# A change to a kernel

A Trainium2 kernel in Tile for eight cores. Each change is traced through the code before it is run; then its result is given, and at the end why.

## The inputs

From the reference program:

~~~python
D_MODEL = 2048
BATCH = 1
SEQ = 256
DEPTH = 1
N_META = 16
GRID_W = 64
C_HY = 1024
HY_ORDER = 2
HY_EMB = 33
HY_HID = 64
SHORT_K = 3
C_FN = 1024
FN_GROUPS = 4
C_NA = 1024
NA_HEADS = 16
NA_HEAD_DIM = C_NA // NA_HEADS
NA_KH_MAX = 8
NA_KW = 16
NA_QB = 16
NA_KU = 32
N_BRANCH = 3
EPS = 1e-6
NEG_INF = -1e30
SPLIT_SIZES = ((HY_ORDER + 1) * C_HY, C_HY, C_FN, C_FN, 3 * C_NA, C_NA, N_BRANCH * D_MODEL)
N_IN = sum(SPLIT_SIZES)
kernel_name = 'hybrid_hyena_fnet_natten_encoder'
_drawn_inputs = setup_float32
def setup_float32(seed: int = 0) -> dict:
    key = jax.random.key(0)
    ks = jax.random.split(key, 24)
    def nrm(k, shape, std):
        return std * jax.random.normal(k, shape, jnp.float32)
    L = SEQ + N_META
    decay0 = jnp.linspace(math.log(1e-2) / 1.5, math.log(1e-2) / 0.3, C_HY, dtype=jnp.float32)
    return {
        'x': nrm(ks[0], (BATCH, SEQ, D_MODEL), 1.0),
        'meta_tokens': nrm(ks[1], (N_META, D_MODEL), 1.0),
        'norm_g': 1.0 + nrm(ks[2], (DEPTH, D_MODEL), 0.02),
        'w_in': nrm(ks[3], (DEPTH, D_MODEL, N_IN), D_MODEL ** -0.5),
        'hy_conv_w': nrm(ks[4], (DEPTH, SHORT_K, (HY_ORDER + 1) * C_HY), SHORT_K ** -0.5),
        'hy_conv_b': nrm(ks[5], (DEPTH, (HY_ORDER + 1) * C_HY), 0.02),
        'hy_flt_w1': nrm(ks[6], (DEPTH, HY_EMB, HY_HID), HY_EMB ** -0.5),
        'hy_flt_b1': nrm(ks[7], (DEPTH, HY_HID), 0.1),
        'hy_flt_w2': nrm(ks[8], (DEPTH, HY_HID, HY_HID), HY_HID ** -0.5),
        'hy_flt_b2': nrm(ks[9], (DEPTH, HY_HID), 0.1),
        'hy_flt_w3': nrm(ks[10], (DEPTH, HY_HID, HY_HID), HY_HID ** -0.5),
        'hy_flt_b3': nrm(ks[11], (DEPTH, HY_HID), 0.1),
        'hy_flt_w4': nrm(ks[12], (DEPTH, HY_HID, HY_ORDER * 2 * C_HY), 0.5 * L ** -0.5),
        'hy_flt_freq': 1.0 + nrm(ks[13], (DEPTH, HY_HID), 0.1),
        'hy_decay': jnp.broadcast_to(decay0, (DEPTH, HY_ORDER, 2, C_HY)) + nrm(ks[14], (DEPTH, HY_ORDER, 2, C_HY), 0.1),
        'hy_skip': nrm(ks[15], (DEPTH, HY_ORDER, C_HY), 0.5),
        'na_rpb': nrm(ks[16], (DEPTH, NA_HEADS, 2 * NA_KH_MAX - 1, 2 * NA_KW - 1), 0.1),
        'na_meta_bias': nrm(ks[17], (DEPTH, NA_HEADS, N_META), 0.1),
        'w_branch_a': nrm(ks[18], (DEPTH, C_HY, D_MODEL), C_HY ** -0.5),
        'w_branch_b': nrm(ks[19], (DEPTH, C_FN, D_MODEL), C_FN ** -0.5),
        'w_branch_c': nrm(ks[20], (DEPTH, C_NA, D_MODEL), C_NA ** -0.5),
        'w_out': nrm(ks[21], (DEPTH, D_MODEL, D_MODEL), D_MODEL ** -0.5),
        'final_g': 1.0 + nrm(ks[22], (D_MODEL,), 0.02),
    }
def setup_float32(seed=0):
    import zlib
    import numpy as np
    out = dict(_drawn_inputs(seed))
    spreads = {}
    factors = {'norm_g': 4.802,
     'hy_conv_b': 3.776,
     'na_rpb': 50.936,
     'na_meta_bias': 173.157,
     'final_g': 22.656}
    for name, (base, spread) in spreads.items():
        noise = np.random.default_rng([zlib.crc32(name.encode()), seed]).standard_normal(out[name].shape)
        drawn = base * np.exp(spread * noise) if base else spread * noise
        out[name] = jnp.asarray(drawn.astype(out[name].dtype))
    for name, factor in factors.items():
        out[name] = (out[name] * factor).astype(out[name].dtype)
    return out
def setup_inputs():
    return {k: jnp.asarray(v).astype(jnp.bfloat16) for k, v in setup_float32(0).items()}
~~~

## The kernel

This version passes the check below. Parts that the changes do not touch are left out, as marked.

~~~python
import math
import ml_dtypes
import numpy as np
from concourse import bass, mybir
from concourse.replica_groups import get_cc_xor_peer_info
BF = mybir.dt.bfloat16
F32 = mybir.dt.float32
ACT = mybir.ActivationFunctionType
ALU = mybir.AluOpType
AX = mybir.AxisListType
L = 272
NM = 16
P = 128
ALL = ("core_a", "core_b", "hbm")
def input_shard_spec():
    return {
        "hy_decay": (None, None, None, ALL),
        "hy_skip": (None, None, ALL),
        "na_rpb": (None, ALL, None, None),
        "na_meta_bias": (None, ALL, None),
        "w_branch_a": (None, None, ALL),
        "w_branch_b": (None, None, ALL),
        "w_branch_c": (None, None, ALL),
        "w_out": (None, None, ALL),
        "final_g": (ALL,),
    }
def _bf(a):
    return np.ascontiguousarray(a.astype(np.float32).astype(ml_dtypes.bfloat16))
def _constants():
# ... lines 30 to 32 left out
    fwd = np.stack([np.cos(ang), -np.sin(ang)], axis=1)
    inv = np.stack([np.cos(ang).T / L, -np.sin(ang).T / L], axis=1)
    a2 = 2 * np.pi * pos[:, None] * pos[None, NM:] / L
    seqm = np.stack([np.cos(a2), -np.sin(a2)], axis=1)
    c = np.arange(256, dtype=np.float64)
    ac = 2 * np.pi * c[:, None] * c[None, :] / 256
    s = 0.25 / math.sqrt(L * 256)
    chm = np.stack([np.cos(ac), np.sin(ac)], axis=1) * s
    chm = np.stack([chm[:, :, 0:128], np.roll(chm[:, :, 128:256], 128, axis=0)], axis=0).reshape(2, 256, 256)
    f32 = np.float32
    t = np.linspace(0.0, 1.0, L, dtype=f32)
    bands = 16
    w = (2.0 * math.pi * np.arange(L, dtype=f32) / L)[:, None]
    f = np.linspace(1e-4, bands - 1, bands, dtype=f32)[None, :]
    feats = np.concatenate([t[:, None], np.cos(f * w), -np.sin(f * w)], axis=-1).T
    negt = np.zeros((128, 3), f32)
    for k in range(3):
        n = min(128, L - k * 128)
# ... lines 51 to 55 left out
    mask = np.where(ok, 0.0, -1e30)
    mask = np.concatenate([mask[::-1], mask[::-1]], axis=0)
    flip = np.zeros((128, 128))
    for b in (0, 64):
        flip[b + np.arange(64), b + 63 - np.arange(64)] = 1.0
    def main(m):
        n = m.shape[2]
        return _bf(m[:256].reshape(2, 128, 2, n).transpose(1, 0, 2, 3).reshape(128, 4, n))
    three = {}
    for n, m in (("fwd", fwd), ("inv", inv), ("seqm", seqm)):
        three[n] = main(m)
        three[n + "_t"] = _bf(m[256:])
    blk = _bf(np.arange(128)[:, None] // 8 == np.arange(16)[None, :])
    blk8 = _bf(np.arange(128)[:, None] // 8 == np.arange(128)[None, :] // 8)
    fpad = np.zeros((128, L), f32)
    fpad[:33] = feats
    early = np.concatenate([np.concatenate([negt, np.zeros((128, 1), f32)], 1).view(ml_dtypes.bfloat16),
                            _bf(np.eye(128)), _bf(mask), _bf(flip)], axis=1)
    feat = np.concatenate([_bf(fpad), blk, blk8], axis=1)
    return dict(three, chm=_bf(chm), early=np.ascontiguousarray(early).view(f32), feat=feat)
def kernel(tc, ins, outs):
    nc = tc.nc
    C = {k: nc.inline_tensor(v, name="cst_" + k) for k, v in _constants().items()}
    pid = nc.sync.partition_id()
    pidp = nc.gpsimd.partition_id()
    out = outs[0]
    win = ins["w_in"].rearrange("o (k p) n -> p (o k) n", p=128)
    groups = [list(range(8))]
    E = mybir.EngineType
    with (
        tc.sbuf_pool(name="sb", bufs=1) as sb,
        tc.sbuf_pool(name="wk", bufs=2) as wk,
        tc.psum_pool(name="pz", bufs=3) as pz,
        tc.psum_pool(name="pt", bufs=2) as pt,
        tc.psum_pool(name="pm", bufs=3) as pm,
        tc.manual_schedule(engines={E.SP, E.Pool, E.PE}),
    ):
        def T(shape, name, dt=BF, tag=None):
            return sb.tile(list(shape), dt, name=name, tag=tag or name)
        mm = nc.tensor.matmul
# ... lines 96 to 117 left out
        wz = {}
        def loadw(key, col, n):
            if key not in wz:
                wz[key] = T((128, 16, n), "wz_" + key, tag="xtok" if key == "mb" else None)
            nc.sync.dma_start(out=wz[key][:], in_=win[:, :, bass.ds(col, n)])
        wz["ma"] = T((128, 16, 256), "wz_ma")
        for a, b in ((0, 4), (4, 8), (8, 16)):
            nc.sync.dma_start(out=wz["ma"][:, a:b, :], in_=win[:, a:b, bass.ds(pid * 256 + 10240, 256)])
        nc.sync.dma_start(out=feat[:], in_=C["feat"][:, :])
        nc.sync.dma_start(out=xm[0:16, :], in_=ins["meta_tokens"][:, :])
        xmq = T((128, 256), "xmq")
        nc.sync.dma_start(out=xmq[:], in_=ins["meta_tokens"].rearrange("t (q c) -> (t q) c", q=8))
        w2 = T((64, 64), "w2")
        nc.sync.dma_start(out=w2[:], in_=ins["hy_flt_w2"][0, :, :])
        w3 = T((64, 64), "w3")
        nc.sync.dma_start(out=w3[:], in_=ins["hy_flt_w3"][0, :, :])
        loadw("mc", pid * 256 + 10240 + 4096, 256)
        loadw("u", pid * 128, 128)
        xT = T((128, 16, L), "xT")
        xTs = T((128, 16, L), "xTs")
        ys = {b: T((128, 256), "ys_" + b) for b in "abc"}
        yg = {b: T((128, 8, 256), "yg_" + b) for b in "abc"}
        ms = [T((128, 256), "ms0"), T((128, 128), "ms1"), T((128, 128), "ms2")]
        mg = [T((128, 8, 256), "mg0"), T((128, 8, 128), "mg1"), T((128, 8, 128), "mg2")]
        fT = [T((128, 384), "fT%d" % i) for i in range(2)]
        hs = [T((128, 130), "hs0", F32), T((128, 66), "hs1", F32), T((128, 66), "hs2", F32)]
        hg0 = T((128, 8, 130), "hg0", F32)
        hg1 = T((128, 2, 8, 66), "hg1", F32)
        recvs = [t[:] for t in (yg["a"], yg["b"], yg["c"], *mg, hg0)] + [fT[1][:, 0:L]] + [hg1[:, i] for i in range(2)]
        with tc.collective(replica_groups=groups, shared_outs=recvs, sems=10) as cc:
            def gather(dst, src, i):
                inc = cc.remote_dma_broadcast_einops(dst, src, remote_sem=cc.sems[i], repeat="R p f -> S p R f")
                cc.wait_inc(cc.sems[i], inc, acquire=[dst])
            w1 = T((33, 64), "w1")
            nc.gpsimd.dma_start(out=w1[:], in_=ins["hy_flt_w1"][0, :, :])
            for i, n in enumerate(("hy_flt_b1", "hy_flt_b2", "hy_flt_b3", "hy_flt_freq")):
                nc.gpsimd.dma_start(out=sm[i:1 + i, 0:64], in_=ins[n][:, :])
            fwd = T((128, 3, 2, 384), "fwd")
            inv = T((128, 3, 2, 384), "inv")
            seqm = T((128, 3, 2, 256), "seqm")
            def pad(t):
                nc.gpsimd.memset(t[:, 0:2, :, 272:384], 0.0)
                nc.gpsimd.memset(t[:, 2, :, :], 0.0)
            mhalf = T((128, 2), "mhalf", F32)
            nc.vector.memset(mhalf[:], -0.5)
            ones = T((128, 128), "ones")
            nc.vector.memset(ones[:], 1.0)
            blkf = T((128, 128), "blkf", F32)
            eighth = T((128, 128), "eighth")
# ... lines 167 to 171 left out
            pwarm = pt.tile([128, 256], F32, name="pwarm", tag="tp")
            def warm(n):
                for _ in range(n):
                    mm(pwarm[:], zt[:, 0:128], zt[:], start=True, stop=True)
            junk = xTs[:].rearrange("p k t -> p (k t)")
            msq = T((128, 3), "msq", F32)
# ... lines 178 to 180 left out
            with tc.manual_schedule(engines={E.DVE, E.Activation}):
                warm(15)
                pgx = pt.tile([128, 128], BF, name="pgx", tag="tp")
                nc.scalar.activation(junk[:, 1024:2048], x2[:, 0, 1024:2048], ACT.Square, accum_out=ssq[:, 1:2])
                for t in range(2):
                    for h in range(2):
                        p = pm.tile([128, 8, 128], BF, name="ptx", tag="mx")
# ... lines 188 to 193 left out
                        if h == 0:
                            for q in range(0, 8, 8 - 4 * t):
                                e = q + 8 - 4 * t
                                nc.vector.tensor_tensor(
                                    xT[:, q:e, lo:lo + 128], p[:, q:e, :],
                                    gT[:, q:e].unsqueeze(2).broadcast_to([128, e - q, 128]), ALU.mult)
                        else:
                            for i in range(8):
                                nc.scalar.activation(xT[:, 8 + i, lo:lo + 128], p[:, i, :], ACT.Copy, scale=gT[:, 8 + i:9 + i])
                nc.vector.scalar_tensor_tensor(
                    junk[:, 0:1024], x2[:, 0, 0:1024], 1.0, x2[:, 0, 0:1024], ALU.mult, ALU.mult, accum_out=ssq[:, 0:1])
# ... lines 205 to 207 left out
                MAGIC = 12582912.0
                sins = []
                us_ = {}
                def sine_in(i, w, h_in):
                    ph = pm.tile([64, L], F32, name="ph", tag="mx")
                    mm(ph[:], w[:], h_in, start=True, stop=True)
                    u_ = T((64, L), "mlp_u%d" % i, F32, tag="mlp_u")
                    nc.scalar.activation(u_[:], ph[:], ACT.Identity, bias=fqb[:, i:1 + i], scale=fq[:])
                    us_[i] = u_
                def sine_mod(i):
                    u_ = us_[i]
                    r_ = T((64, L), "mlp_r%d" % i, F32, tag="mlp_r")
                    nc.vector.tensor_scalar(r_[:], u_[:], MAGIC, MAGIC, ALU.add, ALU.subtract)
                    nc.vector.tensor_tensor(u_[:], u_[:], r_[:], ALU.subtract)
                def sine_out(i, h_out):
                    sins.append(nc.scalar.activation(h_out, us_[i][:], ACT.Sin, scale=6.2831845))
                hh = [wk.tile([64, L], BF, name="mlp_h") for _ in range(2)]
                xres = T((128, 2, 256), "xres")
                nc.gpsimd.tensor_copy(xres[:], x2[:, :, bass.ds(pidp * 256, 256)])
                pad(fwd)
                h3 = T((64, 384), "h3")
                nc.gpsimd.memset(h3[:, 272:384], 0.0)
                pad(inv)
                nc.gpsimd.memset(seqm[:, 2, :, :], 0.0)
                pads = {}
                for n in ("upad", "x1pad", "vT"):
                    pads[n] = T((128, 384), n)
                    nc.gpsimd.memset(pads[n][:, 272:384], 0.0)
                qz = T((128, 2, 256), "qz")
                nc.gpsimd.memset(qz[:], 0.0)
                Vz = T((128, 2, 3, 128), "Vz")
                nc.gpsimd.memset(Vz[:], 0.0)
                pes = T((128, 4, 384), "pes")
                nc.gpsimd.memset(pes[:, :, 272:384], 0.0)
                for i in range(2):
                    nc.gpsimd.memset(fT[i][:, 272:384], 0.0)
                def load3(dst, name, n):
                    nc.sync.dma_start(out=dst[:, 0:2, :, 0:n].rearrange("p k c j -> p (k c) j"), in_=C[name][:, :, :])
                    nc.sync.dma_start(out=dst[0:16, 2, :, 0:n], in_=C[name + "_t"][:, :, :])
                cv = T((12, 128), "cv")
                nc.sync.dma_start(
                    out=cv[0:9, :],
                    in_=ins["hy_conv_w"].rearrange("o t (b c) -> (o t b) c", c=1024)[:, bass.ds(pid * 128, 128)])
                nc.sync.dma_start(
                    out=cv[9:12, :],
                    in_=ins["hy_conv_b"].rearrange("o (b c) -> (o b) c", c=1024)[:, bass.ds(pid * 128, 128)])
                loadw("x1", pid * 128 + 1024, 128)
                w4 = T((64, 4, 128), "w4")
                nc.sync.dma_start(
                    out=w4[:],
                    in_=ins["hy_flt_w4"].rearrange("o h (q c) -> (o h) q c", c=1024)[:, :, bass.ds(pid * 128, 128)])
                dec = T((128, 512), "dec")
                nc.sync.dma_start(
                    out=dec[:], in_=ins["hy_decay"].rearrange("a o d c -> a (o d c)")[0, :].partition_broadcast(128))
                skip = T((1, 256), "skip")
                nc.sync.dma_start(out=skip[:], in_=ins["hy_skip"].rearrange("a o c -> a (o c)"))
                loadw("fn", pid * 128 + 4096, 128)
                load3(fwd, "fwd", 272)
                loadw("x2", pid * 128 + 2048, 128)
                load3(inv, "inv", 272)
                loadw("hg", pid * 128 + 3072, 128)
                loadw("q", pid * 128 + 6144, 128)
                loadw("k", pid * 128 + 7168, 128)
                rpt = T((128, 2, 256), "rpt")
                for h in range(2):
                    for lo in range(2):
                        nc.sync.dma_start(
                            out=rpt[64 * lo:64 * lo + 64, h, :],
                            in_=bass.AP(ins["na_rpb"], h * 465 + (5 - lo) * 31 - 48, [[1, 64], [1, 256]]))
                mbt = T((128, 2, 16), "mbt")
                nc.sync.dma_start(
                    out=mbt[:].rearrange("p h m -> p (h m)"),
                    in_=ins["na_meta_bias"].rearrange("a h m -> a (h m)")[0, :].partition_broadcast(128))
                loadw("v", pid * 128 + 8192, 128)
                loadw("ng", pid * 128 + 9216, 128)
                load3(seqm, "seqm", 256)
                chm = T((128, 2, 256), "chm")
                nc.sync.dma_start(out=chm[:], in_=C["chm"].rearrange("h (k p) n -> h p k n", p=128)[bass.ds(pid % 2, 1), :, :, :].rearrange("h p k n -> (h p) k n"))
                loadw("fg", pid * 128 + 5120, 128)
                loadw("mb", pid * 256 + 10240 + 2048, 256)
                wac = T((128, 16, 256), "wb_ac", tag="xT")
                wb = {"a": wac[:, 0:8], "c": wac[:, 8:16], "b": T((128, 8, 256), "wb_b", tag="xm")}
                for b in "acb":
                    nc.sync.dma_start(out=wb[b][:, :, :], in_=ins["w_branch_" + b].rearrange("o (k p) n -> p (o k) n", p=128))
                def zhalf(p, key, c0, lo, h, src=xTs):
                    for i in range(8 * h, 8 * h + 8):
                        mm(p[:, lo:L], wz[key][:, i, c0:c0 + 128], src[:, i, lo:L], start=(i == 0), stop=(i == 15))
                def zproj(key, c0=0, lo=0, between=None):
                    p = pz.tile([128, L], F32, name="pzt", tag="z")
                    zhalf(p, key, c0, lo, 0)
                    if between:
                        between()
                    zhalf(p, key, c0, lo, 1)
                    return p
                tg = {}
                def gate(p, b, m):
                    t = T((128, 256), "tg_%s%d" % (b, m))
                    nc.scalar.activation(t[:], p[:, 16:L], ACT.Tanh, scale=0.5)
                    tg[b, m] = t
                def merge_gate(b, m, between=None):
                    gate(zproj("m" + b, m * 128, 16, between), b, m)
                def short_conv(p, b, o, lo):
                    cw = lambda t: cvT[:, 3 * t + b:1 + 3 * t + b]
                    acc = wk.tile([128, L], F32, name="cacc")
                    nc.scalar.activation(acc[:, lo:L], p[:, lo:L], ACT.Identity, bias=cvT[:, 9 + b:10 + b], scale=cw(1))
                    a = max(lo, 1)
                    nc.vector.scalar_tensor_tensor(acc[:, a:L], p[:, a - 1:L - 1], cw(0), acc[:, a:L], ALU.mult, ALU.add)
                    nc.vector.scalar_tensor_tensor(o[:, lo:L - 1], p[:, lo + 1:L], cw(2), acc[:, lo:L - 1], ALU.mult, ALU.add)
                    nc.vector.tensor_copy(o[:, L - 1:L], acc[:, L - 1:L])
                def gate2(p, name):
                    th = wk.tile([128, 256], F32, name="gth")
                    nc.scalar.activation(th[:], p[:, 16:L], ACT.Tanh, scale=0.5)
                    g = T((128, 256), name)
                    nc.vector.scalar_tensor_tensor(g[:], th[:], 1.0, p[:, 16:L], ALU.add, ALU.mult)
                    return g
                def to_tok(src, name):
                    p = pt.tile([128, 3, 128], BF, name="ptt", tag="tp")
                    for k in range(3):
                        nc.tensor.transpose(p[:, k, :], src[:, k * 128:(k + 1) * 128], ident)
                    t = T((128, 3, 128), name)
                    nc.scalar.activation(t[:], p[:], ACT.Copy)
                    return t
                def spectrum(v, o):
                    V = wk.tile([128, 2, 384], BF, name="Vs")
                    for c in range(2):
                        pv = pm.tile([128, 3, 128], F32, name="pv", tag="mx")
                        for m in range(3):
                            for k in range(3):
                                mm(pv[:, m, :], fwd[:, k, c, m * 128:(m + 1) * 128], v[:, k, :], start=(k == 0), stop=(k == 2))
                        nc.scalar.activation(V[:, c, :], pv[:].rearrange("p a b -> p (a b)"), ACT.Copy)
                    t1 = wk.tile([128, 2, 384], BF, name="sp1")
                    t2 = wk.tile([128, 2, 384], BF, name="sp2")
                    kr = Kf[:, 0, o, :, :].rearrange("p a b -> p (a b)").unsqueeze(1).broadcast_to([128, 2, 384])
                    ki = Kf[:, 1, o, :, :].rearrange("p a b -> p (a b)").unsqueeze(1).broadcast_to([128, 2, 384])
                    nc.vector.tensor_tensor(t1[:], V[:], kr, ALU.mult)
                    nc.vector.tensor_tensor(t2[:], V[:], ki, ALU.mult)
                    R = wk.tile([128, 2, 3, 128], BF, name="spR")
                    Rf = R[:].rearrange("p c a b -> p c (a b)")
                    nc.vector.tensor_tensor(Rf[:, 0, :], t1[:, 0, :], t2[:, 1, :], ALU.add)
                    nc.vector.tensor_tensor(Rf[:, 1, :], t1[:, 1, :], t2[:, 0, :], ALU.subtract)
                    return R
                pe_ = {}
                zs = {}
                def early_gate(b, m, h):
                    if h == 0:
                        pe_[b, m] = pz.tile([128, L], F32, name="pzt", tag="z")
                    zhalf(pe_[b, m], "m" + b, m * 128, 16, h, xT)
                def rescale(b, m):
                    zs[b, m] = T((128, 256), "zs_%s%d" % (b, m))
                    nc.vector.tensor_tensor(zs[b, m][:], pe_[b, m][:, 16:L], rB[:, 16:L], ALU.mult)
                early_gate("a", 0, 0)
                early_gate("a", 1, 0)
                pmt = pt.tile([128, 16, 16], BF, name="pmt", tag="tp")
# ... lines 361 to 365 left out
                early_gate("a", 0, 1)
                nc.vector.tensor_tensor(ssq[:, 0:4:2], ssq[:, 0:4:2], ssq[:, 1:4:2], ALU.add)
                nc.vector.tensor_scalar(msq[:, 0:2], ssq[:, 0:4:2], 1.0 / 2048.0, 1e-6, ALU.mult, ALU.add)
                nc.gpsimd.tensor_tensor(rst[:, 0:2], msq[:, 0:2], mhalf[:], ALU.pow)
                nc.vector.tensor_tensor(
                    xT[:, :, 0:16], pmt[:], gT[:].unsqueeze(2).broadcast_to([128, 16, 16]), ALU.mult)
                early_gate("a", 1, 1)
                pms = pt.tile([128, 1], F32, name="pms", tag="tp")
                mm(pms[:], blkf[:], ssq[:, 4:5], start=True, stop=True)
                psm = pt.tile([128, 128], BF, name="psm", tag="tp")
                nc.tensor.transpose(psm[:], sm[:], ident)
# ... lines 377 to 393 left out
                pB = pt.tile([128, L], F32, name="pB", tag="tp")
# ... lines 395 to 401 left out
                def scale_tokens(c):
                    nc.vector.tensor_tensor(
                        xTs[:, 4 * c:4 * c + 4, :], xT[:, 4 * c:4 * c + 4, :],
                        rB[:].unsqueeze(1).broadcast_to([128, 4, L]), ALU.mult)
# ... lines 406 to 413 left out
                pcv = pt.tile([128, 12], BF, name="pcv", tag="tp")
# ... lines 415 to 427 left out
            def filters():
                for k in range(3):
                    pk = pm.tile([128, 512], F32, name="pk", tag="mx")
                    mm(pk[:], h3[:, k * 128:(k + 1) * 128], w4[:].rearrange("h q c -> h (q c)"), start=True, stop=True)
                    ex = wk.tile([128, 512], F32, name="ex")
                    nc.scalar.activation(ex[:], ad[:], ACT.Exp, scale=negt[:, k:k + 1])
                    nc.vector.tensor_tensor(kk[:, k, :, :].rearrange("p q c -> p (q c)"), pk[:], ex[:], ALU.mult)
                nc.vector.tensor_copy(
                    kk[0:1, 0, :, :].rearrange("p (o d) c -> p o d c", d=2)[:, :, 1, :],
                    skip[:].rearrange("p (o c) -> p o c", o=2))
            def filter_parts(dst, a, b, op):
                for k in range(3):
                    kv = kk[:, k, :, :].rearrange("p (o d) c -> p o d c", d=2)
                    nc.vector.tensor_tensor(dst[:, k, :, :], kv[:, :, a, :], kv[:, :, b, :], op)
            upad, x1pad, vT = pads["upad"], pads["x1pad"], pads["vT"]
            with tc.manual_schedule(engines={E.DVE, E.Activation}):
                pu = zproj("u")
                px1 = zproj("x1", between=filters)
                short_conv(pu, 0, upad, 0)
                filter_parts(ksum, 0, 1, ALU.add)
                filter_parts(kdif, 1, 0, ALU.subtract)
                short_conv(px1, 1, x1pad, 0)
                for b in "ac":
                    for m in range(2):
                        t = T((128, 256), "tg_%s%d" % (b, m))
                        nc.scalar.activation(t[:], zs[b, m][:], ACT.Tanh, scale=0.5)
                        tg[b, m] = t
                pf = zproj("fn")
                nc.scalar.activation(fT[0][:, 0:L], pf[:], ACT.Copy)
            for arm in tc.SwitchCoreId([E.Pool], n=128):
                peer = get_cc_xor_peer_info(arm.logical % 128, 1)
                cc.remote_dma(fT[1][:, 0:L], fT[0][:, 0:L], remote_sem=cc.sems[9], pid=peer.peer_pid,
                              routing_id=peer.peer_routing_id, dma_engine_mask=peer.peer_dma_mask)
            cc.wait_inc(cc.sems[9], 16, acquire=[fT[1][:, 0:L]])
            uT = to_tok(upad, "uT")
            Kf = T((128, 2, 2, 3, 128), "Kf")
            for m in range(3):
                pK = pm.tile([128, 2, 256], F32, name="pK", tag="mx")
                for c in range(2):
                    src = ksum if c == 0 else kdif
                    for k in range(3):
                        mm(pK[:, c, :], fwd[:, k, c, m * 128:(m + 1) * 128],
                           src[:, k, :, :].rearrange("p o c -> p (o c)"), start=(k == 0), stop=(k == 2))
                nc.scalar.activation(Kf[:, 0, :, m, :], pK[:, 0, :].rearrange("p (o c) -> p o c", o=2), ACT.Copy)
                nc.vector.tensor_copy(Kf[:, 1, :, m, :], pK[:, 1, :].rearrange("p (o c) -> p o c", o=2))
            R1 = spectrum(uT, 0)
            px2 = zproj("x2")
            x2 = T((128, L), "x2c")
            short_conv(px2, 2, x2, 16)
            x1T = to_tok(x1pad, "x1T")
            pc = pm.tile([128, 3, 128], F32, name="pc", tag="mx")
            for m in range(3):
                for i in range(6):
                    k, c = i // 2, i % 2
                    mm(pc[:, m, :], inv[:, k, c, m * 128:(m + 1) * 128], R1[:, c, k, :], start=(i == 0), stop=(i == 5))
            z2 = T((128, 3, 128), "z2")
            nc.vector.tensor_tensor(z2[:], pc[:], x1T[:], ALU.mult)
            phg = zproj("hg", 0, 16)
            sg = gate2(phg, "sg_a")
            xga = T((128, 256), "xga")
            nc.vector.scalar_tensor_tensor(xga[:], sg[:], 0.25, x2[:, 16:L], ALU.mult, ALU.mult)
            R2 = spectrum(z2, 1)
            pq = zproj("q", 0, 16)
            nc.scalar.activation(qz[0:64, 0, :], pq[0:64, 16:L], ACT.Copy, scale=0.125)
            nc.vector.tensor_scalar(qz[64:128, 1, :], pq[64:128, 16:L], 0.125, None, ALU.mult)
            pk_ = zproj("k")
            kT = T((128, L), "kT")
            nc.vector.tensor_copy(kT[:], pk_[:])
            pya = pm.tile([128, 256], F32, name="pya", tag="mx")
            for i in range(6):
                k, c = i // 2, i % 2
                mm(pya[:], R2[:, c, k, :], inv[:, k, c, 16:272], start=(i == 0), stop=(i == 5))
            nc.vector.tensor_tensor(ys["a"][:], pya[:], xga[:], ALU.mult)
            gather(yg["a"][:], ys["a"][:], 0)
            rp = T((128, 2, 6, 64), "rp")
            for h in range(2):
                win6 = rpt[:, h, 0:64].unsqueeze(1).broadcast_to([128, 6, 64])
                win6 = bass.AP(win6.tensor, win6.offset, [win6.ap[0], [31, 6], [1, 64]])
                nc.vector.tensor_tensor(rp[:, h], win6, mask.unsqueeze(1).broadcast_to([128, 6, 64]), ALU.add)
            pv_ = zproj("v")
            nc.scalar.activation(vT[:, 0:L], pv_[:], ACT.Copy)
            def scores(h, t):
                ps = pm.tile([128, L], F32, name="ps", tag="mx")
                mm(ps[:], qz[:, h, t * 128:(t + 1) * 128], kT[:], start=True, stop=False)
                mm(ps[:, 16:L], flip, rp[:, h, 2 - 2 * t:6 - 2 * t, :].rearrange("p j c -> p (j c)"), start=False, stop=False)
                mm(ps[:, 0:16], ident, mbt[:, h, :], start=False, stop=True)
                nmx = wk.tile([128, 1], F32, name="nmx")
                nc.vector.tensor_reduce(nmx[:], ps[:], axis=AX.X, op=ALU.max, negate=True)
                pe = pes[:, 2 * h + t, 0:L]
                sme = wk.tile([128, 1], F32, name="sme")
                nc.scalar.activation(pe, ps[:], ACT.Exp, bias=nmx[:], accum_out=sme[:])
                rs = wk.tile([128, 1], F32, name="rs")
                nc.vector.reciprocal(rs[:], sme[:])
                nc.vector.tensor_scalar(pe, pe, rs[:], None, ALU.mult)
            PT = T((128, 2, 3, 256), "PT")
            def probs(h):
                ptp = pt.tile([128, 3, 256], BF, name="ptp", tag="tp")
                for t in range(2):
                    for k in range(3):
                        nc.tensor.transpose(ptp[:, k, t * 128:(t + 1) * 128], pes[:, 2 * h + t, k * 128:(k + 1) * 128], ident)
                if h == 0:
                    nc.scalar.activation(PT[:, h, :, :], ptp[:], ACT.Copy)
                else:
                    nc.vector.tensor_copy(PT[:, h, :, :], ptp[:])
            for h, t in ((0, 0), (0, 1), (1, 0)):
# ... lines 533 to 535 left out
            ptv = pt.tile([128, 3, 128], BF, name="ptv", tag="tp")
# ... lines 537 to 540 left out
            def attend():
                po = pm.tile([128, 256], F32, name="po", tag="mx")
                for i in range(6):
                    h, k = i // 3, i % 3
                    mm(po[:], Vz[:, h, k, :], PT[:, h, k, :], start=(i == 0), stop=(i == 5))
                nc.vector.scalar_tensor_tensor(ys["c"][:], po[:], 0.25, sgc[:], ALU.mult, ALU.mult)
                gather(yg["c"][:], ys["c"][:], 1)
            pfg = zproj("fg", 0, 16, between=lambda: probs(0))
            sgb = gate2(pfg, "sg_b")
            probs(1)
            A = T((128, 3, 256), "A")
            for k in range(3):
                pa = pm.tile([128, 256], F32, name="pa", tag="mx")
                for c in range(2):
                    mm(pa[:], fT[c][:, k * 128:(k + 1) * 128], chm[:, c, :], start=(c == 0), stop=(c == 1))
                nc.vector.tensor_copy(A[:, k, :], pa[:])
            def seq_dft():
                pyb = pm.tile([128, 256], F32, name="pyb", tag="mx")
                for i in range(6):
                    k, c = i // 2, i % 2
                    mm(pyb[:], A[:, k, c * 128:(c + 1) * 128], seqm[:, k, c, :], start=(i == 0), stop=(i == 5))
                nc.vector.tensor_tensor(ys["b"][:], pyb[:], sgb[:], ALU.mult)
                gather(yg["b"][:], ys["b"][:], 2)
            merge_gate("b", 0, between=attend)
            merge_gate("b", 1, between=seq_dft)
            wo = T((128, 16, 256), "wo", tag="wz_ma")
            nc.gpsimd.memset(wo[0:1, 0, 0:1], 0.0)
            nc.sync.dma_start(out=wo[:], in_=ins["w_out"].rearrange("o (k p) n -> p (o k) n", p=128))
            def branches(m, t0, n, dst):
                acc = None
                for b in "acb":
                    p = pm.tile([128, n], F32, name="pb", tag="mx")
                    for r in range(8):
                        nc.tensor.matmul(p[:], wb[b][:, r, m * 128:(m + 1) * 128], yg[b][:, r, t0:t0 + n], start=(r == 0), stop=(r == 7))
                    t = wk.tile([128, 256], F32, name="mt_" + b, tag={"a": "cacc", "c": "gth", "b": "sp1"}[b])[:, 0:n]
                    nc.vector.scalar_tensor_tensor(t, tg[b, m][:, t0:t0 + n], 1.0, p[:], ALU.add, ALU.mult)
                    if acc is None:
                        acc = t
                    elif b == "c":
                        nc.vector.tensor_tensor(acc, acc, t, ALU.add)
                    else:
                        nc.vector.tensor_tensor(dst[:], acc, t, ALU.add)
            branches(0, 0, 256, ms[0])
            gather(mg[0][:], ms[0][:], 3)
            branches(1, 0, 128, ms[1])
            gather(mg[1][:], ms[1][:], 4)
            fg = T((128, 256), "fgain")
            nc.gpsimd.memset(fg[0:1, 0:1], 0.0)
# ... lines 589 to 596 left out
            with tc.manual_schedule(engines={E.DVE, E.Activation}):
                def project(i, t, c0, n, o0):
                    po_ = pm.tile([128, n], F32, name="pout", tag="mx")
                    for m in range(2):
                        for r in range(8):
                            lhs = mg[0][:, r, t * 128:(t + 1) * 128] if m == 0 else mg[1 + t][:, r, :]
                            mm(po_[:], lhs, wo[:, 2 * r + m, c0:c0 + n], start=(m == 0 and r == 0), stop=False)
                    mm(po_[:], ident, xres[:, t, c0:c0 + n], start=False, stop=True)
                    jk = wk.tile([128, 128], BF, name="jk")
                    e = (128, 64, 64)[i] + (o0 > 0)
                    nc.scalar.activation(jk[:, 0:n], po_[:], ACT.Square, accum_out=hs[i][:, e:e + 1])
                    nc.vector.tensor_tensor(hs[i][:].bitcast(BF)[:, o0:o0 + n], po_[:], fg[:, c0:c0 + n], ALU.mult)
# ... lines 609 to 616 left out
                def rms(ssqs, t, k):
                    tot = T((128, 1), "tot%d" % t, F32)
                    jt = T((128, 16), "jt%d" % t, F32)
                    nc.vector.scalar_tensor_tensor(
                        jt[:] if k is None else jt[:].rearrange("p (r e) -> p r e", e=k), ssqs, 1.0 / 2048.0,
                        eps[:, t:t + 1].broadcast_to([128, 16]) if k is None else eps[:, t:t + 1].unsqueeze(2).broadcast_to([128, 8, k]),
                        ALU.mult, ALU.add, accum_out=tot[:])
                    fr_ = T((128, 1), "frs%d" % t, F32)
                    nc.vector.reciprocal(tot[:], tot[:])
                    nc.scalar.activation(fr_[:], tot[:], ACT.Sqrt)
                    return fr_
# ... lines 628 to 631 left out
                def scale(eng, t, r0, r1, fr_):
                    if t == 0:
                        src, dst = h0[:, r0:r1, 0:256], o0[:, r0:r1].rearrange("p r a c -> p r (a c)")
                    else:
                        src, dst = h1[:, :, r0:r1, 0:128].rearrange("p a r c -> p r a c"), o1[:, r0:r1]
                    if eng == "v":
                        nc.vector.tensor_scalar(dst, src, fr_[:], None, ALU.mult)
                    else:
                        nc.scalar.activation(dst, src, ACT.Copy, scale=fr_[:])
                def store(t, r0, r1):
                    nc.sync.dma_start(out=out[0, t * 128:(t + 1) * 128, r0 * 256:r1 * 256],
                                      in_=(o0, o1)[t][:, r0:r1].rearrange("p r a c -> p (r a c)"))
# ... lines 644 to 656 left out
~~~

## The check

Each version is built for the chip and then run in the instruction-level simulator with its race detector on. The run must end, and the outputs must be finite and agree with the reference within bounds. A version can fail by a data race, a semaphore race, a deadlock, NaN or inf, wrong values, a read of memory that it has not written, or a refusal by the build. The simulator fills memory that was never written with NaN and refuses most reads of bytes that still belong to an earlier tile. Tile gives a tile its slot at its first write; tiles of one tag take their slots in the order in which the code first writes them, while other ready work may be reordered; a deadlock over slots is found when the kernel is built.

## Change 1, to the kernel above

~~~diff
--- before.py
+++ after.py
@@ -61,10 +61,19 @@
     def main(m):
         n = m.shape[2]
         return _bf(m[:256].reshape(2, 128, 2, n).transpose(1, 0, 2, 3).reshape(128, 4, n))
-    three = {}
-    for n, m in (("fwd", fwd), ("inv", inv), ("seqm", seqm)):
-        three[n] = main(m)
-        three[n + "_t"] = _bf(m[256:])
+    def main2(m):
+        return _bf(m[:256].reshape(2, 128, -1).transpose(1, 0, 2))
+    def block(parts, rows):
+        out = np.zeros((rows, parts[0][1].shape[1]))
+        for at, m in parts:
+            out[at:at + m.shape[0]] = m
+        return _bf(out)
+    cosf, sinf = fwd[:, 0], fwd[:, 1]
+    fwd = np.concatenate([cosf[:, :256], sinf[:, :256], cosf[:, 256:], np.zeros((L, 16)), sinf[:, 256:]], axis=1)[:, None]
+    three = dict(fwd=main2(fwd), fwd_t=_bf(fwd[256:, 0]), inv=main(inv), seqm=main(seqm))
+    ir, ii = inv[256:, 0], inv[256:, 1]
+    three["inv_r"] = block([(0, ir), (32, ir), (64, ii), (96, ii)], 128)
+    three["seqm_r"] = block([(0, seqm[256:, 0]), (32, seqm[256:, 1])], 64)
     blk = _bf(np.arange(128)[:, None] // 8 == np.arange(16)[None, :])
     blk8 = _bf(np.arange(128)[:, None] // 8 == np.arange(128)[None, :] // 8)
     fpad = np.zeros((128, L), f32)
@@ -143,7 +152,7 @@
         hs = [T((128, 130), "hs0", F32), T((128, 66), "hs1", F32), T((128, 66), "hs2", F32)]
         hg0 = T((128, 8, 130), "hg0", F32)
         hg1 = T((128, 2, 8, 66), "hg1", F32)
-        recvs = [t[:] for t in (yg["a"], yg["b"], yg["c"], *mg, hg0)] + [fT[1][:, 0:L]] + [hg1[:, i] for i in range(2)]
+        recvs = [t[:] for t in (yg["a"], yg["b"], yg["c"], *mg, hg0)] + [fT[1][:, 0:304]] + [hg1[:, i] for i in range(2)]
         with tc.collective(replica_groups=groups, shared_outs=recvs, sems=10) as cc:
             def gather(dst, src, i):
                 inc = cc.remote_dma_broadcast_einops(dst, src, remote_sem=cc.sems[i], repeat="R p f -> S p R f")
@@ -152,12 +161,12 @@
             nc.gpsimd.dma_start(out=w1[:], in_=ins["hy_flt_w1"][0, :, :])
             for i, n in enumerate(("hy_flt_b1", "hy_flt_b2", "hy_flt_b3", "hy_flt_freq")):
                 nc.gpsimd.dma_start(out=sm[i:1 + i, 0:64], in_=ins[n][:, :])
-            fwd = T((128, 3, 2, 384), "fwd")
-            inv = T((128, 3, 2, 384), "inv")
-            seqm = T((128, 3, 2, 256), "seqm")
-            def pad(t):
-                nc.gpsimd.memset(t[:, 0:2, :, 272:384], 0.0)
-                nc.gpsimd.memset(t[:, 2, :, :], 0.0)
+            fwd = T((128, 3, 896), "fwd")
+            inv = T((128, 2, 2, 384), "inv")
+            invr = T((128, 384), "invr")
+            seqm = T((128, 2, 2, 256), "seqm")
+            seqr = T((128, 256), "seqr")
+            Ar = T((128, 128), "Ar")
             mhalf = T((128, 2), "mhalf", F32)
             nc.vector.memset(mhalf[:], -0.5)
             ones = T((128, 128), "ones")
@@ -224,11 +233,14 @@
                 hh = [wk.tile([64, L], BF, name="mlp_h") for _ in range(2)]
                 xres = T((128, 2, 256), "xres")
                 nc.gpsimd.tensor_copy(xres[:], x2[:, :, bass.ds(pidp * 256, 256)])
-                pad(fwd)
+                nc.gpsimd.memset(fwd[:, 0:2, 560:896], 0.0)
+                nc.gpsimd.memset(fwd[:, 2, :], 0.0)
                 h3 = T((64, 384), "h3")
                 nc.gpsimd.memset(h3[:, 272:384], 0.0)
-                pad(inv)
-                nc.gpsimd.memset(seqm[:, 2, :, :], 0.0)
+                nc.gpsimd.memset(inv[:, :, :, 272:384], 0.0)
+                nc.gpsimd.memset(invr[:, 272:384], 0.0)
+                nc.gpsimd.memset(seqr[:], 0.0)
+                nc.gpsimd.memset(Ar[:], 0.0)
                 pads = {}
                 for n in ("upad", "x1pad", "vT"):
                     pads[n] = T((128, 384), n)
@@ -241,9 +253,6 @@
                 nc.gpsimd.memset(pes[:, :, 272:384], 0.0)
                 for i in range(2):
                     nc.gpsimd.memset(fT[i][:, 272:384], 0.0)
-                def load3(dst, name, n):
-                    nc.sync.dma_start(out=dst[:, 0:2, :, 0:n].rearrange("p k c j -> p (k c) j"), in_=C[name][:, :, :])
-                    nc.sync.dma_start(out=dst[0:16, 2, :, 0:n], in_=C[name + "_t"][:, :, :])
                 cv = T((12, 128), "cv")
                 nc.sync.dma_start(
                     out=cv[0:9, :],
@@ -262,9 +271,14 @@
                 skip = T((1, 256), "skip")
                 nc.sync.dma_start(out=skip[:], in_=ins["hy_skip"].rearrange("a o c -> a (o c)"))
                 loadw("fn", pid * 128 + 4096, 128)
-                load3(fwd, "fwd", 272)
+                nc.sync.dma_start(out=fwd[:, 0:2, 0:560], in_=C["fwd"][:, :, :])
+                nc.sync.dma_start(out=fwd[0:16, 2, 0:560], in_=C["fwd_t"][:, :])
+                for dst, src in ((576, 512), (608, 544), (640, 512), (736, 512), (800, 544)):
+                    nc.gpsimd.tensor_copy(fwd[:, :, dst:dst + 16], fwd[:, :, src:src + 16])
+                nc.gpsimd.tensor_scalar(fwd[:, :, 832:848], fwd[:, :, 544:560], -1.0, None, ALU.mult)
                 loadw("x2", pid * 128 + 2048, 128)
-                load3(inv, "inv", 272)
+                nc.sync.dma_start(out=inv[:, :, :, 0:L].rearrange("p k c j -> p (k c) j"), in_=C["inv"][:, :, :])
+                nc.sync.dma_start(out=invr[:, 0:L], in_=C["inv_r"][:, :])
                 loadw("hg", pid * 128 + 3072, 128)
                 loadw("q", pid * 128 + 6144, 128)
                 loadw("k", pid * 128 + 7168, 128)
@@ -280,7 +294,8 @@
                     in_=ins["na_meta_bias"].rearrange("a h m -> a (h m)")[0, :].partition_broadcast(128))
                 loadw("v", pid * 128 + 8192, 128)
                 loadw("ng", pid * 128 + 9216, 128)
-                load3(seqm, "seqm", 256)
+                nc.sync.dma_start(out=seqm[:].rearrange("p k c j -> p (k c) j"), in_=C["seqm"][:, :, :])
+                nc.sync.dma_start(out=seqr[0:64, :], in_=C["seqm_r"][:, :])
                 chm = T((128, 2, 256), "chm")
                 nc.sync.dma_start(out=chm[:], in_=C["chm"].rearrange("h (k p) n -> h p k n", p=128)[bass.ds(pid % 2, 1), :, :, :].rearrange("h p k n -> (h p) k n"))
                 loadw("fg", pid * 128 + 5120, 128)
@@ -329,22 +344,24 @@
                     return t
                 def spectrum(v, o):
                     V = wk.tile([128, 2, 384], BF, name="Vs")
-                    for c in range(2):
+                    for c, cols in ((0, (0, 128, 512)), (1, (256, 384))):
                         pv = pm.tile([128, 3, 128], F32, name="pv", tag="mx")
-                        for m in range(3):
+                        for m, col in enumerate(cols):
                             for k in range(3):
-                                mm(pv[:, m, :], fwd[:, k, c, m * 128:(m + 1) * 128], v[:, k, :], start=(k == 0), stop=(k == 2))
-                        nc.scalar.activation(V[:, c, :], pv[:].rearrange("p a b -> p (a b)"), ACT.Copy)
-                    t1 = wk.tile([128, 2, 384], BF, name="sp1")
-                    t2 = wk.tile([128, 2, 384], BF, name="sp2")
-                    kr = Kf[:, 0, o, :, :].rearrange("p a b -> p (a b)").unsqueeze(1).broadcast_to([128, 2, 384])
-                    ki = Kf[:, 1, o, :, :].rearrange("p a b -> p (a b)").unsqueeze(1).broadcast_to([128, 2, 384])
-                    nc.vector.tensor_tensor(t1[:], V[:], kr, ALU.mult)
-                    nc.vector.tensor_tensor(t2[:], V[:], ki, ALU.mult)
-                    R = wk.tile([128, 2, 3, 128], BF, name="spR")
-                    Rf = R[:].rearrange("p c a b -> p c (a b)")
-                    nc.vector.tensor_tensor(Rf[:, 0, :], t1[:, 0, :], t2[:, 1, :], ALU.add)
-                    nc.vector.tensor_tensor(Rf[:, 1, :], t1[:, 1, :], t2[:, 0, :], ALU.subtract)
+                                mm(pv[:, m, :], fwd[:, k, col:col + 128], v[:, k, :], start=(k == 0), stop=(k == 2))
+                        n = 128 * len(cols)
+                        nc.scalar.activation(V[:, c, 0:n], pv[:].rearrange("p a b -> p (a b)")[:, 0:n], ACT.Copy)
+                    t1 = wk.tile([128, 2, 256], BF, name="sp1")
+                    t2 = wk.tile([128, 2, 256], BF, name="sp2")
+                    kr = Kf[:, 0, o, :, :].rearrange("p a b -> p (a b)").unsqueeze(1).broadcast_to([128, 2, 256])
+                    ki = Kf[:, 1, o, :, :].rearrange("p a b -> p (a b)").unsqueeze(1).broadcast_to([128, 2, 256])
+                    nc.vector.tensor_tensor(t1[:], V[:, :, 0:256], kr, ALU.mult)
+                    nc.vector.tensor_tensor(t2[:], V[:, :, 0:256], ki, ALU.mult)
+                    R = wk.tile([128, 5, 128], BF, name="spR")
+                    Rf = R[:].rearrange("p a b -> p (a b)")
+                    nc.vector.tensor_tensor(Rf[:, 0:256], t1[:, 0, :], t2[:, 1, :], ALU.add)
+                    nc.vector.tensor_tensor(Rf[:, 256:512], t1[:, 1, :], t2[:, 0, :], ALU.subtract)
+                    nc.vector.tensor_tensor(Rf[:, 512:640], V[:, 0, 256:384], Kr[:, o, :], ALU.mult)
                     return R
                 pe_ = {}
                 zs = {}
@@ -454,22 +471,30 @@
                         tg[b, m] = t
                 pf = zproj("fn")
                 nc.scalar.activation(fT[0][:, 0:L], pf[:], ACT.Copy)
+                nc.scalar.activation(fT[0][:, 288:304], pf[:, 256:L], ACT.Copy)
             for arm in tc.SwitchCoreId([E.Pool], n=128):
                 peer = get_cc_xor_peer_info(arm.logical % 128, 1)
-                cc.remote_dma(fT[1][:, 0:L], fT[0][:, 0:L], remote_sem=cc.sems[9], pid=peer.peer_pid,
+                cc.remote_dma(fT[1][:, 0:304], fT[0][:, 0:304], remote_sem=cc.sems[9], pid=peer.peer_pid,
                               routing_id=peer.peer_routing_id, dma_engine_mask=peer.peer_dma_mask)
-            cc.wait_inc(cc.sems[9], 16, acquire=[fT[1][:, 0:L]])
+            cc.wait_inc(cc.sems[9], 16, acquire=[fT[1][:, 0:304]])
             uT = to_tok(upad, "uT")
-            Kf = T((128, 2, 2, 3, 128), "Kf")
-            for m in range(3):
+            Kf = T((128, 2, 2, 2, 128), "Kf")
+            for m in range(2):
                 pK = pm.tile([128, 2, 256], F32, name="pK", tag="mx")
                 for c in range(2):
                     src = ksum if c == 0 else kdif
                     for k in range(3):
-                        mm(pK[:, c, :], fwd[:, k, c, m * 128:(m + 1) * 128],
+                        mm(pK[:, c, :], fwd[:, k, c * 256 + m * 128:c * 256 + (m + 1) * 128],
                            src[:, k, :, :].rearrange("p o c -> p (o c)"), start=(k == 0), stop=(k == 2))
                 nc.scalar.activation(Kf[:, 0, :, m, :], pK[:, 0, :].rearrange("p (o c) -> p o c", o=2), ACT.Copy)
                 nc.vector.tensor_copy(Kf[:, 1, :, m, :], pK[:, 1, :].rearrange("p (o c) -> p o c", o=2))
+            Kr = T((128, 2, 128), "Kr")
+            pK = pm.tile([128, 256], F32, name="pKr", tag="mx")
+            for i in range(6):
+                k, c = i // 2, i % 2
+                mm(pK[:], fwd[:, k, 640 + 128 * c:768 + 128 * c],
+                   (ksum if c == 0 else kdif)[:, k, :, :].rearrange("p o c -> p (o c)"), start=(i == 0), stop=(i == 5))
+            nc.scalar.activation(Kr[:].rearrange("p o c -> p (o c)"), pK[:], ACT.Copy)
             R1 = spectrum(uT, 0)
             px2 = zproj("x2")
             x2 = T((128, L), "x2c")
@@ -477,9 +502,9 @@
             x1T = to_tok(x1pad, "x1T")
             pc = pm.tile([128, 3, 128], F32, name="pc", tag="mx")
             for m in range(3):
-                for i in range(6):
-                    k, c = i // 2, i % 2
-                    mm(pc[:, m, :], inv[:, k, c, m * 128:(m + 1) * 128], R1[:, c, k, :], start=(i == 0), stop=(i == 5))
+                for i in range(5):
+                    lhs = inv[:, i % 2, i // 2, m * 128:(m + 1) * 128] if i < 4 else invr[:, m * 128:(m + 1) * 128]
+                    mm(pc[:, m, :], lhs, R1[:, i, :], start=(i == 0), stop=(i == 4))
             z2 = T((128, 3, 128), "z2")
             nc.vector.tensor_tensor(z2[:], pc[:], x1T[:], ALU.mult)
             phg = zproj("hg", 0, 16)
@@ -494,9 +519,9 @@
             kT = T((128, L), "kT")
             nc.vector.tensor_copy(kT[:], pk_[:])
             pya = pm.tile([128, 256], F32, name="pya", tag="mx")
-            for i in range(6):
-                k, c = i // 2, i % 2
-                mm(pya[:], R2[:, c, k, :], inv[:, k, c, 16:272], start=(i == 0), stop=(i == 5))
+            for i in range(5):
+                rhs = inv[:, i % 2, i // 2, 16:272] if i < 4 else invr[:, 16:272]
+                mm(pya[:], R2[:, i, :], rhs, start=(i == 0), stop=(i == 4))
             nc.vector.tensor_tensor(ys["a"][:], pya[:], xga[:], ALU.mult)
             gather(yg["a"][:], ys["a"][:], 0)
             rp = T((128, 2, 6, 64), "rp")
@@ -548,17 +573,22 @@
             pfg = zproj("fg", 0, 16, between=lambda: probs(0))
             sgb = gate2(pfg, "sg_b")
             probs(1)
-            A = T((128, 3, 256), "A")
+            A = T((128, 2, 256), "A")
             for k in range(3):
                 pa = pm.tile([128, 256], F32, name="pa", tag="mx")
                 for c in range(2):
                     mm(pa[:], fT[c][:, k * 128:(k + 1) * 128], chm[:, c, :], start=(c == 0), stop=(c == 1))
-                nc.vector.tensor_copy(A[:, k, :], pa[:])
+                if k < 2:
+                    nc.vector.tensor_copy(A[:, k, :], pa[:])
+                else:
+                    for c in range(2):
+                        nc.vector.tensor_copy(Ar[32 * c:32 * c + 32, :], pa[32 * c:32 * c + 32, c * 128:(c + 1) * 128])
             def seq_dft():
                 pyb = pm.tile([128, 256], F32, name="pyb", tag="mx")
-                for i in range(6):
+                for i in range(4):
                     k, c = i // 2, i % 2
-                    mm(pyb[:], A[:, k, c * 128:(c + 1) * 128], seqm[:, k, c, :], start=(i == 0), stop=(i == 5))
+                    mm(pyb[:], A[:, k, c * 128:(c + 1) * 128], seqm[:, k, c, :], start=(i == 0), stop=False)
+                mm(pyb[:], Ar[:], seqr[:], start=False, stop=True)
                 nc.vector.tensor_tensor(ys["b"][:], pyb[:], sgb[:], ALU.mult)
                 gather(yg["b"][:], ys["b"][:], 2)
             merge_gate("b", 0, between=attend)
~~~

### Trace

1. Hunks in order.
   - `_constants`: `fwd` becomes 560 columns; `inv_r` (128 rows) and `seqm_r` (64 rows) are added.
   - `recvs`: `fT[1]` is shared as `0:304`, formerly `0:L` (272).
   - Tiles: `fwd` (3,896), `inv` and `seqm` lose k=2; `invr`, `seqr`, `Ar` are new.
   - Pool memsets: ranges changed; the `fT[i][:, 272:384]` memset stays as context.
   - Loads: direct DMAs, five Pool copies, one Pool `tensor_scalar`.
   - `spectrum`: packed third block, `R` of five blocks.
   - `fT[0]`: second copy at 288:304; the remote DMA and its acquire cover 0:304.
   - `Kf` loses m=2; `Kr` is new (its PSUM tile `pKr` has the `mx` tag).
   - Inverse loops: five matmuls. `A`, `Ar`, `seq_dft`: five matmuls.

2. Constant shapes. `cosf` and `sinf` are (272,272). The concatenation is 256+256+16+16+16 = 560. `main2` gives (128,2,560), matching `fwd[:, 0:2, 0:560]`; the tail is (16,560). `block` takes 272 columns for `inv` and 256 for `seqm`. `seqr[0:64, :]` receives 64 rows, and the rest stay zero. The angle construction is left out, but its order was already fixed by the unchanged `fwd`/`inv` use.

3. Is every byte of `fwd` written? For k=0,1 the DMA covers 0:560 and the memset 560:896. For k=2 the memset covers 0:896 and the DMA rewrites rows 0:16. Copies read 512:528 and 544:560, after the DMA by tracked dependencies. Destinations 576, 608, 640, 736, 800, 832, each 16 wide, touch neither source. Copies stay on their own partitions, so no read crosses the Q7 cores. All bytes have a writer.

4. Can Pool block for ever on the `fwd` DMA? SP reaches it after `cv`, `x1`, `w4`, `dec`, `skip`, `fn`, which go to fresh tiles. Its own wait is on Pool memsets earlier in the Pool order. `loadw("mb")`, which reuses `xtok`, comes later on SP. No cycle is visible. Pool's operands are all SBUF bf16, so the PSUM ban in the Trainium skill (PSUM page) is not met.

5. Packed spectrum. Column block 512:640 gives partitions 0 cos, 32 sin, 64 cos, 96 sin, hence Vr, Vi, Vr, Vi. For `Kr`, 640:768 against `ksum` has cos at 640 and 736, partitions 0 and 96. 768:896 against `kdif` has sin at 800, partition 32, and negated sin at 832, partition 64. Products are VrKr, ViKi, -VrKi, ViKr. `invr` has ir, ir, ii, ii at those rows. The sum is ir(VrKr+ViKi)+ii(ViKr-VrKi), the old result.

6. `R` order: `Rf[:, 0:256]` holds real m=0,1; 256:512 imaginary; 512:640 the packed block. At i=0, `inv[:,0,0]` meets real 0; at i=2, `inv[:,0,1]` meets imaginary 0; at i=3, `inv[:,1,1]` meets imaginary 1; at i=4, `invr`. `V[:,1,256:384]` and the third `pv` block for c=1 are unwritten; the reads are `V[:, :, 0:256]` and `V[:, 0, 256:384]`, and the copy is cut at n=256. Neither gap is read.

7. PSUM and space. `pKr` is 1024 B and sits in one bank; its six matmuls start once and stop once. `Kr` is assigned before `spectrum` is called. SBUF: `fwd` +768, `inv` -1536, `invr` +768, `seqm` -1024, `seqr` +512, `Ar` +256, `Kf` -1024, `Kr` +512, `A` -512; the total shrinks. `sp1` is 1024 B and `mt_b` with that tag also needs 1024 B.

8. `Ar`. For k=2, `pa` partitions 0:16 come from fT columns 256:272, 16:32 from 272:288, 32:48 from 288:304, 48:64 from 304:320. The copies take `pa[0:32, 0:128]` and `pa[32:64, 128:256]`, starting at partitions 0 and 32. `seqr` has real rows at 0 and imaginary at 32. Values match the old sum, provided both `fT` halves hold the duplicate and zeros.

9. Who writes `fT[1]` now? Locally, `nc.gpsimd.memset(fT[i][:, 272:384], 0.0)` for i=1. Remotely, the peer's `cc.remote_dma(fT[1][:, 0:304], fT[0][:, 0:304], ...)`. Before the change the remote write ended at 272, exactly where the memset begins. Now columns 272:304, 64 bytes per partition, have two writers.

10. Does anything order them? On the sender, the source `fT[0]` is memset and then written by two activations before the DMA; that is a local order on the peer. On the receiver, `cc.wait_inc(cc.sems[9], 16, acquire=[fT[1][:, 0:304]])` orders later reads after the peer's data, not the peer's data after this core's memset. Pool order puts this core's memset before this core's own send, which writes the peer's memory. The gathers on sems 0 to 8 all come later. What remains is the collective's readiness signal for `shared_outs`.

11. Where does that readiness stand? The buffers are handed over in `with tc.collective(replica_groups=groups, shared_outs=recvs, sems=10)`, while the memset is traced inside that block, after the hand-over. A signal sent at entry says nothing of a memset issued afterwards. The peer may then write once its own `fT[0]` is ready. Even a memset that finishes far earlier in time has no semaphore path to the peer's write. The signal's exact emission point is not printed, so a later placement could cover it; no printed line shows one.

12. The consequence on values: if the memset runs first, as the long chain before `pf` suggests, results are right. The fault is then an unordered pair of writes, which a race detector reports without wrong numbers.

13. Weighing. The arithmetic, initialisation, space and Pool operands close. The one access left open is the overlap of the local memset and the peer's write at `fT[1][:, 272:304]`; the old boundary at 272 kept them disjoint. Forecast: a data race, with some chance that the readiness signal follows the memset and the version passes.

Verdict before the run: it fails with a data race (chance of passing: 36 in 100).

### Result

The version failed with a data race.

~~~text
concourse.bass_interp.WorkerRaceCondition: Worker process crashed during simulation: 2 (exit code 1), 3 (exit code 1), 5 (exit code 1), 7 (exit code 1)
Worker 2 raised bass_rust.RaceCondition: Multi-core race on fT1_161: prior op issued by core 1, current op issued by core 0 (detected on core 1)
WRITE(fT1_161) without proper synchronization with prior op WRITE(fT1_161) which is core 1 Pool instruction #25, but this WRITE is only synchronized with core 1 Pool instructions through #4.
Prior Instruction I-302 :  PL Memset wait:S[DMAHOSTGEN0_88]>=16 out=[dt.bfloat16@fT1_161_set+272:[[384, 128], [1, 112]]] mode=Const constant=0  layer=timed_kernel
Current Instruction I-616 :  PL RemoteDMAHostgenTriggerAnt wait:S[monotonic_255]>=R[Pool_monotonic_255_cnt] out=[dt.bfloat16@fT1_161_set:[[384, 128], [1, 304]]] in=[dt.bfloat16@fT0_160_set:[[384, 128], [1, 304]]] local_sem_update=SyncUpdate(sync_type='semaphore', id=132, ant_name='DMAHOSTGEN1_88', update_mode='sem-add-imm', update_value=16, update_reg=None) dma_engine_masks=[65535] alu_ops=[0] n_srcs=[1] n_dsts=[1] dst_core_ids=[5] dst_routing_ids=[0] dst_write_sems=[110] dst_write_sem_names=['collective_9_88'] src_core_ids=[256] src_read_sems=[256] src_read_sem_names=['']  layer=timed_kernel
Prior Instruction Traceback:
File "kernel.py", line 255, in kernel
nc.gpsimd.memset(fT[i][:, 272:384], 0.0)
Current Instruction Traceback:
File "kernel.py", line 477, in kernel
cc.remote_dma(fT[1][:, 0:304], fT[0][:, 0:304], remote_sem=cc.sems[9], pid=peer.peer_pid,
(The other workers' errors are in this exception's `raised`, and on stderr.)
~~~

## Trying a fix

Steps 9 to 11 found this. Prior instruction I-302, core 1's Pool #25, is the memset at offset 272, 112 wide; current I-616, issued by core 0, writes 304 columns and is ordered only through #4. `fT[1]` needs its local memset to start at 304.

~~~diff
--- before.py
+++ after.py
@@ -253,5 +253,5 @@
                 nc.gpsimd.memset(pes[:, :, 272:384], 0.0)
                 for i in range(2):
-                    nc.gpsimd.memset(fT[i][:, 272:384], 0.0)
+                    nc.gpsimd.memset(fT[i][:, (272, 304)[i]:384], 0.0)
                 cv = T((12, 128), "cv")
                 nc.sync.dma_start(
~~~

The local memset of `fT[1]` now covers 304:384 and the peer writes 0:304, so the two are disjoint. Columns 272:288 still become zero, because the peer sends them from its own `fT[0]`, where the memset stays at 272:384. Every byte that the `pa` matmuls read keeps a writer, and no count or size changes. The stop may have hidden a later fault in `Ar` or the values, but both close on paper. Chance of passing: 90 in 100.

The patched version passed the check.

The pass confirms that disjoint ranges for the local memset and the peer's push remove the race, and that no second fault lay behind it in the check; the patched version was not run on a chip. The patch cures the overlap, adds no order and gives up no part of the change: the push still carries 304 columns. The printed code shows no other memset inside a buffer that peers write.

## Why change 1 failed

The rule comes from the message: a peer's write must be synchronized with the receiver's earlier write to the same bytes. Before the change no such order was needed, because the push ended at the column where the memset began. Only the checker objects, as far as the printed evidence goes: the memset comes early, the push after the `fn` projection, and no run shows the zeros landing last.

The trace in hindsight. The forecast was right, and steps 9 to 11 decided it. These counts hold: 560 columns, five matmuls, 64 bytes. Step 11 left open where the readiness signal falls; the message does not name that signal but settles that nothing covers the memset. Step 2 rested on the omitted angle lines. The patched version settles the constants, the packed spectrum and the build within the check's bounds.

To carry over. When a change widens a remote push into a shared buffer, compare its new range with every local write to that buffer traced after the collective opens, such as a padding memset. Where they overlap, the ranges must be kept apart or the two writes must be ordered; the receiver's `wait_inc` does not order the peer's write after an earlier local one.
